# A change to a kernel

A Trainium2 kernel in raw Bass. Each change is traced through the code before it is run; then its result is given, and at the end why.

## The inputs

From the reference program:

~~~python
D_MODEL = 1024
BATCH = 1
SEQ = 1024
DEPTH = 1
DEC_BATCH = 1
DEC_SEQ = 512
PAST_LEN = 128
D_S5 = D_MODEL // 2
S5_GROUP = 16
S5_GROUPS = D_S5 // S5_GROUP
S5_STATE = 64
N_DIR = 2
D_CONV = D_MODEL // 2
CONV_WIDTH = 3
N_MEM = 256
XATTN_HEADS = 4
XATTN_HEAD_DIM = D_MODEL // XATTN_HEADS
D_FF = -(-8 * D_MODEL // (3 * 256)) * 256
N_GATES = 2
D_IN = D_S5 + 3 * D_CONV + N_GATES * D_MODEL
EPS = 1e-6
DT_MIN = 1e-3
DT_MAX = 1e-1
kernel_name = "hybrid_s5_shortconv_memxattn_encoder"
~~~

The reference program's inputs, by name, type and shape:

~~~text
x_prompt: float32 [1, 1024, 1024]
x_sample: float32 [1, 512, 1024]
mem_prompt: float32 [1, 256, 1024]
mem_sample: float32 [1, 256, 1024]
norm_mix_g: float32 [1, 1024]
w_in: float32 [1, 1024, 4096]
b_gate: float32 [1, 2048]
s5_a_re: float32 [1, 2, 32, 64]
s5_a_im: float32 [1, 2, 32, 64]
s5_log_dt: float32 [1, 2, 32]
s5_b_re: float32 [1, 2, 32, 64, 16]
s5_b_im: float32 [1, 2, 32, 64, 16]
s5_c_re: float32 [1, 2, 32, 16, 64]
s5_c_im: float32 [1, 2, 32, 16, 64]
s5_d: float32 [1, 512]
w_glu_a: float32 [1, 512, 1024]
w_glu_b: float32 [1, 512, 1024]
conv_w: float32 [1, 3, 512]
w_conv_out: float32 [1, 512, 1024]
w_o: float32 [1, 1024, 1024]
norm_xattn_g: float32 [1, 1024]
norm_mem_g: float32 [1, 1024]
w_q: float32 [1, 1024, 1024]
w_kv: float32 [1, 1024, 2048]
w_xo: float32 [1, 1024, 1024]
norm_ffn_g: float32 [1, 1024]
w_gate_up: float32 [1, 1024, 5632]
w_down: float32 [1, 2816, 1024]
norm_final_g: float32 [1024]
~~~

## The kernel

This version passes the check below. Parts that the changes do not touch are left out, as marked.

~~~python
import math
import concourse.bass as bass
from concourse import mybir
F32 = mybir.dt.float32
F32R = mybir.dt.float32r
I32 = mybir.dt.int32
ALU = mybir.AluOpType
ACT = mybir.ActivationFunctionType
AX = mybir.AxisListType
P = 128
D = 1024
KT = D // P
T_PROMPT, T_SAMPLE = 1024, 512
T = T_PROMPT + T_SAMPLE
BLK = 512
NB = T // BLK
NMEM = 256
M2 = 2 * NMEM
HEADS, HD = 4, 256
# ... lines 20 to 27 left out
C = 8
NC = T // C
NCP, NCS = T_PROMPT // C, T_SAMPLE // C
# ... lines 31 to 47 left out
RINGF, RAWS = 6, 3
G_STEPS = FT
# ... lines 50 to 55 stand in the diff
Y_SPLITS = (GROUPS // 4, 3 * GROUPS // 8, GROUPS // 2 - 1)
B11, T2, B21, T3, T1, T4, B22 = range(7)
STAGED = (T1, B11, T3, B22, T2, B21, T4)
OPIECES = (((0, 0, BLK, 0),), ((0, BLK, GRP, 0), (1, 0, 2 * BLK - GRP, GRP - BLK)), ((1, 2 * BLK - GRP, GRP, 0),))
# ... lines 60 to 81 left out
def build(nc, io, scratch):
# ... lines 83 to 102 left out
    rcol = keep("rcol", [4])
# ... lines 104 to 112 left out
    def at(name, kb, shape, dt=F32):
        assert w0 + kb * K + 4 * math.prod(shape) <= nc.sbuf_usable_end, name
        return nc.alloc_sbuf_tensor_at(name, [P] + shape, dt, offset=w0 + int(kb * K))
    MN = at("MN", 0, [2, KT, M2], F32R)
    MEM = at("MEM", 32, [KT, M2])
    XS = [at(f"XS{n}", kb, [T]) for n, kb in enumerate((48, 54, 36, 42))]
    SQ = at("SQ", 60, [2, T])
    ACC = at("ACC", 72, [T])
# ... lines 121 to 127 stand in the diff
    BX, BY, CX, CY, BBX, BBY = (at(n, 36 + 2 * i, [GROUPS, GP]) for i, n in
                                enumerate(("BX", "BY", "CX", "CY", "BBX", "BBY")))
# ... lines 130 to 135 left out
    UB = at("UB", 48, [2, C, NC])
# ... lines 137 to 139 left out
    TT = at("TT", 60.5, [2, BLK])
    COS = at("COS", 73, [2, T])
# ... lines 142 to 149 left out
    TG = at("TG", 73, [2, BLK])
# ... lines 151 to 159 left out
    ACC2 = at("ACC2", 82, [T])
    NT = at("NT", 88, [BLK])
# ... lines 162 to 170 stand in the diff
    YL = low("YL", 0, [HT, C, NC])
    WO += [low(f"WO{q}", 42 + 6 * q, [QUAD, 2, P]) for q in range(1, GROUPS // QUAD)]
# ... lines 173 to 178 left out
    EH = [low(f"EH{n}", kb, [BLK], F32R) for n, kb in enumerate(RINGS)]
    EL = [low(f"EL{n}", kb + 2, [BLK], F32R) for n, kb in enumerate(RINGS)]
    SW = [at(f"SW{n}", 48 + 2 * n, [BLK]) for n in range(4)]
# ... lines 182 to 194 left out
    SH = [at(f"SH{n}", 88.5 + 1.5 * n, [HB], F32R) for n in range(3)]
    XD = nc.dram_tensor("scratch_XD", (7, 2, P, HT, HB), F32).ap()
# ... lines 197 to 203 stand in the diff
    def S(name):
        if name not in sem:
            sem[name] = nc.alloc_semaphore(name)
        return sem[name]
# ... lines 208 to 211 left out
    res, evac = S("results"), S("evacuated")
    def loop(eng, times):
# ... lines 214 to 219 stand in the diff
        return slice(b * BLK, (b + 1) * BLK)
    def bank(q):
# ... lines 222 to 224 left out
    def states_of(g, slot, n, odd):
        pairs = slice((slot + 1 + odd) // 2, (slot + 1 + odd) // 2 + n // 2)
# ... lines 227 to 231 left out
    def yl_block(b):
        return YL[:, HT - 1, :, b * BLK // C:(b + 1) * BLK // C].rearrange("p t c -> p c t")
# ... lines 234 to 239 left out
    def gcol(g, b):
        return slice(g * GRP + b * HB, g * GRP + (b + 1) * HB)
    def acol(b):
        return slice(b * HB, (b + 1) * HB)
# ... lines 244 to 247 left out
    def operand(kind, rg, ru):
        gate, up = raw_tile(rg), raw_tile(ru)
        return (gate[:, 0:BLK], SW[1][:], gate[:, BLK:], SW[2][:], SW[0][:], up[:, BLK:], SW[3][:])[kind]
    def down_operand(m, rd):
        return RAW[(rd + m // 2) % RAWS][:, m % 2 * BLK:(m % 2 + 1) * BLK]
# ... lines 253 to 258 left out
    def _(sp):
        def weights(n, parity, i=0):
            if not (isinstance(i, int) and n + 2 * i < 2):
                sp.wait_ge(wlo, n - 1 + 2 * i)
# ... lines 263 to 273 stand in the diff
            sp.dma_start(dst[:], io[src]).then_inc(S("consts_in"), 16)
        sp.dma_start(s5d[0:GP, :], io["s5_d"]).then_inc(S("consts_in"), 16)
# ... lines 276 to 281 left out
        for j, name in enumerate(("a_re", "a_im", "log_dt")):
            sp.dma_start(PA[:, j, :], io[name]).then_inc(S("params_in"), 16)
        def store_values(half):
# ... lines 285 to 292 stand in the diff
                sp.wait_ge(evac, n - 2)
                sp.dma_start(KV_d[n - 3], KVS[:, (n - 3) % 2, :]).then_inc(S(f"kv_stored{(n - 3) % 2}"), 16)
# ... lines 295 to 300 left out
                store_values(0)
        store_values(1)
# ... lines 303 to 309 stand in the diff
        u_rows = U_d.rearrange("(g p) s c -> p s g c", p=GP)
        def load_v(it, par):
            g = bass.ds(2 * it, 2)
            sp.dma_start(VN[:, par], V_d[:, g, :, :].rearrange("p g d c -> p (g d) c")).then_inc(S(f"s5a_in{par}"), 16)
        def load_w(it, par):
            g = bass.ds(2 * it, 2)
            sp.dma_start(WK[:, par].rearrange("p (g d) c -> p g d c", d=2),
                         W_d[:, g, :].rearrange("p g (d c) -> p g d c", d=2)[:, :, :, 0:P]
# ... lines 318 to 323 stand in the diff
                for par in range(2):
                    sp.wait_ge(S(f"tables_stored{par}"), 2 * 4 * 32)
                sp.wait_ge(S("bb_stored"), 32)
                for par in range(2):
                    load_v(par, par)
# ... lines 329 to 340 stand in the diff
        def s5a_loads(it, par):
            sp.wait_ge(S("v_turned"), it + 1)
# ... lines 343 to 349 left out
        for par in range(2):
            s5a_loads(par, par)
        for par in range(2):
# ... lines 353 to 357 left out
        for par in range(2):
            store_lags(14 + par, par)
        for par in range(2):
# ... lines 361 to 379 left out
        sp.wait_ge(res, RES0["glu"])
# ... lines 381 to 386 left out
        def load_y(q):
            k, half = q // 2, q % 2
            sp.wait_ge(S(f"y_stored{q % 4}"), 16 * (q // 4 + 1))
            for g in range(4 * half, 4 * half + 4):
# ... lines 391 to 393 left out
        def glu_loads(j):
# ... lines 395 to 397 left out
            for dst, src in ((COL[b][:], CO_d[j]), (G2L[:, b], G_d[KT + j]), (G1L[:, b], G_d[j])):
# ... lines 399 to 405 left out
        for k in range(2):
            sp.dma_start(XR[:, k, :], io["xT"][k]).then_inc(S(f"xr_in{k}"), 16)
        def wo(i, more_x):
            for par in range(2):
                weights(SLOT0["wo"] + par + 2, par, i)
                if more_x:
                    sp.wait_ge(evac, RES0["wo"] + NB * (par + 1) + 2 * NB * i)
                    sp.dma_start(XR[:, par, :], tile_of(io["xT"], 2 * i + par + 2)).then_inc(S(f"xr_in{par}"), 16)
# ... lines 414 to 416 left out
        def queries(i):
            for par in range(2):
                weights(SLOT0["q"] + par + 2, par, i)
                sp.wait_ge(evac, RES0["q"] + NB * (par + 1) + 2 * NB * i)
                sp.dma_start(tile_of(Q_d, 2 * i + par), QS[:, par, :]).then_inc(S(f"q_stored{par}"), 16)
# ... lines 422 to 439 stand in the diff
        with nc.sync.Fori(1, 4) as i:
            queries(i)
        for par in range(2):
            sp.wait_ge(S(f"q_stored{par}"), 64)
        for n in range(2, HEADS * NB):
# ... lines 445 to 453 stand in the diff
        def raw_load(r, slot, used):
            if used is not None:
                sp.wait_ge(S("entry_lo"), used)
            sp.dma_start(raw_tile(r)[:], io["W_all"][slot]).then_inc(S(f"raw{r % RAWS}"), 16)
# ... lines 458 to 461 left out
        def y_store(k, g, c):
            sp.dma_start(io["yT"][k, :, c], HR[:, k, c]).then_inc(S("out_stored"), 16)
        for j in range(2, XO_SLOTS):
            xo_weights(j)
            if j == 8:
                sp.wait_ge(S("o_lo"), 2 * HEADS * NB)
                for r in range(3):
                    raw_load(r, FFN_W + r, None)
        for g in range(2):
# ... lines 471 to 473 left out
            for i in range(CHUNKS - 1):
# ... lines 475 to 480 left out
                if g and i >= SIDE:
                    sp.wait_ge(S("y_first"), i - SIDE + 1)
                    y_store(i - SIDE, 0, slice(0, GRP))
# ... lines 484 to 505 left out
    def _(pool):
# ... lines 507 to 511 left out
            then(nc.gpsimd.tensor_tensor(out, a, b, op))
        pool.wait_ge(S("consts_in"), 7 * 16)
# ... lines 514 to 520 stand in the diff
        T1, T2 = TX[:, 0:GD], TX[:, GD:2 * GD]
        plus, minus = sgn[:, 0:1], sgn[:, 1:2]
        step.up(nc.gpsimd.memset(PR[:, 0, :], 1.0))
        then(nc.gpsimd.memset(PI[:, 0, :], 0.0))
        for k in range(1, NPOW):
            tt(T1, PR[:, k - 1, :], AR, ALU.mult)
            tt(T2, PI[:, k - 1, :], AI, ALU.mult)
            tt(PR[:, k, :], T1, T2, ALU.subtract)
# ... lines 529 to 540 left out
        for d in range(2):
            if d:
                pool.wait_ge(S("bb_stored"), 16)
                pool.wait_ge(S("bc_in"), 96)
                for dst, src in ((CX, "CX"), (CY, "CY")):
                    pool.dma_start(dst[:], io[src][1]).then_inc(S("bc_in"), 16)
# ... lines 547 to 556 left out
            tt(BBY[:], BBY[:], bt, ALU.subtract)
            pool.dma_start(BB_d[d], BBX[:]).then_inc(S("bb_stored"), 16)
            if d == 0:
                for dst, src in ((BX, "BX"), (BY, "BY")):
                    pool.dma_start(dst[:], io[src][1]).then_inc(S("bc_in"), 16)
# ... lines 562 to 604 left out
    def _(pe):
        def product(out, w, x, first, last, onto=False):
            pe_mm = nc.tensor.matmul
            pe_mm(out, w[1], x[0], start=first, stop=False, skip_group_check=onto)
            pe_mm(out, w[0], x[1], start=False, stop=False, skip_group_check=onto)
            return pe_mm(out, w[0], x[0], start=False, stop=last, skip_group_check=onto)
# ... lines 611 to 614 left out
        def dense(q, i, each, par, tiles, ins):
            for r, (cols, b) in enumerate((t, b) for t in tiles for b in range(NB)):
                pe.wait_ge(evac, q + r - RING + 1 + each * i)
                for k, c in enumerate(cols):
                    last = product(bank(q + r)[:], wts(par, c), ins(k, b), k == 0, k == len(cols) - 1)
                last.then_inc(res, 1)
        def last_pair(name, norm):
# ... lines 622 to 626 left out
            for k in range(KT):
                for b in range(NB):
                    if k == 0:
                        pe.wait_ge(evac, q + b - RING + 1)
                    last = product(bank(q + b)[:], wts(1, k), xin(k, b), k == 0, k == KT - 1)
                    if k == KT - 1:
                        last.then_inc(res, 1)
# ... lines 634 to 643 left out
        def first_pair(name, ready, norm=None):
# ... lines 645 to 647 left out
            for k in range(KT):
                pe.wait_ge(*ready(k))
                for b in range(NB):
                    last = product(bank(q + b)[:], wts(0, k), xin(k, b), k == 0, k == KT - 1)
                    if k == KT - 1:
                        last.then_inc(res, 1)
# ... lines 654 to 657 left out
            for b in range(NB):
                pe.wait_ge(evac, q + b - RING + 1)
                for k in range(KT):
                    last = product(bank(q + b)[:], wts(1, k), xin(k, b), k == 0, k == KT - 1)
                last.then_inc(res, 1)
                if norm is not None and b == 0:
                    sums(norm, ACC2, range(2, NB))
        def first_half_pair(name, ready, ins):
# ... lines 666 to 668 left out
            for k in range(HT):
                if k < HT - 1:
                    pe.wait_ge(*ready(k, NB - 1 if name == "co" else 0))
                for n in range(2 * NB):
# ... lines 673 to 676 left out
                    last = product(bank(q + n)[:], wts(0, n // NB * HT + k), ins(k, n % NB), k == 0, k == HT - 1)
                    if k == HT - 1:
                        last.then_inc(res, 1)
# ... lines 680 to 691 left out
        def key(n):
# ... lines 693 to 695 left out
            for k in range(KT):
                if n == 0:
                    pe.wait_ge(S("mem_lo"), k + 1)
                last = product(key_bank(n)[:], wts(n % 2, k), (MN[:, 0, k, :], MN[:, 1, k, :]), k == 0, k == KT - 1)
            last.then_inc(res, 1)
        def value(half, j):
            par = j % 2
            pe.wait_ge(wlo, KT + 4 * half + j + 1)
            for m in range(M2 // P):
                rows = slice(m * P, (m + 1) * P)
                if half == 0 and j == 0:
                    pe.wait_ge(evac, KT - 3 + m)
                for kk in range(2):
                    k, cols = 2 * j + kk, slice(kk * BLK, (kk + 1) * BLK)
                    last = product(PS[4 * half + m][:], (MN[:, 0, k, rows], MN[:, 1, k, rows]),
                                   (WHI[:, par, cols], WLO[:, par, cols]), k == 0, k == KT - 1)
            last.then_inc(res, 1)
# ... lines 713 to 717 left out
        for m in range(M2 // P):
# ... lines 719 to 725 left out
        pe.wait_ge(S("mem_rms"), 2)
# ... lines 727 to 819 left out
        def scores(n):
            h, b = divmod(n, NB)
            if n == 1:
# ... lines 823 to 829 stand in the diff
                out = PS[2 * par + lt // 2][:, (lt % 2) * NMEM:(lt % 2 + 1) * NMEM]
                for k in range(2):
# ... lines 832 to 835 left out
        def turned(n):
            pe.wait_ge(S("probs"), 4 * (n + 1))
            if n:
                pe.wait_ge(S("pt_staged"), 2 * n)
            for m in range(2):
# ... lines 841 to 843 left out
                last.then_inc(S("p_turned"), 1)
        def weighted(n):
            h, b = divmod(n, NB)
# ... lines 847 to 856 stand in the diff
        def xo_part(j, b, ks):
            g = j // KT
            for k in ks:
                last = product(xo_bank(j, b), wts(j % 2, k), (ON[g][:, 0, k, acol(b)], ON[g][:, 1, k, acol(b)]),
                               k == 0, k == KT - 1)
            if k == KT - 1:
                last.then_inc(res, 1)
# ... lines 864 to 867 left out
        early = range(2 * (HEADS - 1))
        for n in range(HEADS * NB):
            turned(n)
            if n + 2 < HEADS * NB:
                scores(n + 2)
            else:
                if n == HEADS * NB - 2:
                    pe.wait_ge(wlo, SLOT0["xo"] + 1)
                    pe.wait_ge(S("o_lo"), 2 * NB * (HEADS - 1))
                    pe.wait_ge(S("exps"), 4 * (HEADS * NB - 1))
                xo_part(0, n - (HEADS * NB - 2), early)
            weighted(n)
        pe.wait_ge(S("exps"), 4 * HEADS * NB)
        pe.wait_ge(S("o_lo"), 2 * (HEADS * NB - 1))
        for b in range(2):
            xo_part(0, b, range(2 * (HEADS - 1), KT))
        for j in range(1, XO_SLOTS):
            if j == 2:
                pe.wait_ge(S("pt_staged"), 2 * HEADS * NB)
            if j == KT:
                pe.wait_ge(S("o_lo"), 2 * HEADS * NB)
# ... lines 889 to 900 left out
        def ffn_step(n, p, s, g, first=False, side=False):
            for j, (bk, op) in enumerate(PRODUCTS):
# ... lines 903 to 926 left out
                for a in range(HT):
                    last = product(PS[bk][:, 0:HB], factors((p + j) % RINGF, a), (XH[op][:, a, :], XL[op][:, a, :]),
                                   fresh and a == 0, a == HT - 1, not fresh)
                last.then_inc(S("products"), 1)
        def down(n, p, d):
            for m in range(4):
                pe.wait_ge(S("entry_lo"), n + m + 1)
                for k in range(2):
                    if m == 0:
                        pe.wait_ge(S("act_lo"), 4 * d + 2 * k + 2)
                    for r in range(4):
# ... lines 938 to 940 left out
                        last = product(PS[4 + r][:, 0:HB], factors((p + m) % RINGF, 2 * (r // 2) + k),
# ... lines 942 to 944 left out
        def last_down(n, p, d):
            for b in range(2):
                for m in range(4):
                    pe.wait_ge(S("entry_lo"), n + m + 1)
                    for e in range(2):
# ... lines 950 to 956 left out
                        for k in range(2):
                            pe.wait_ge(S("act_lo"), 4 * d + 2 * k + b + 1)
                            last = product(PS[2 + (idx + 2) % RING][:, 0:HB], factors((p + m) % RINGF, 2 * e + k),
# ... lines 960 to 989 left out
    def _(act):
        def copy(out, in_, scale=1.0):
            return nc.scalar.activation(out, in_, ACT.Copy, scale=scale)
        def hi(m, q, i=0, each=0, di=1):
            par = m % 2
            act.wait_ge(raw[par], 16 * (m // 2 + 1) + 16 * di * i)
            act.wait_ge(res, q + each * i)
            copy(WHI[:, par, :], WR[:, par, :]).then_inc(whi, 1)
# ... lines 998 to 1005 left out
        def mem_square(k):
            if k >= 2:
# ... lines 1008 to 1014 stand in the diff
            nc.scalar.activation(SQ[:, k % 2, :], XS[k % 4][:], ACT.Square).then_inc(S("x_sq"), 1)
        act.dma_start(gains[:], io["gains"]).then_inc(S("gains_in"), 16)
        act.wait_ge(raw[0], 16)
        copy(WHI[:, 0, :], WR[:, 0, :]).then_inc(whi, 1)
# ... lines 1019 to 1025 stand in the diff
        for k in range(4):
            mem_square(k)
# ... lines 1028 to 1031 left out
        act.wait_ge(S("consts_in"), 7 * 16)
        act.wait_ge(S("mem_sums"), 1)
# ... lines 1034 to 1043 stand in the diff
                nc.scalar.activation(PA[:, 10, :], PA[:, 10, :], ACT.Sin).then_inc(S("sines"), 1)
            if n == KT + 5:
# ... lines 1046 to 1058 stand in the diff
                    m = 3 * jj + part
                    hi(SLOT0["conv"] + m + 1, RES0["conv"] + NB * m, i, 6 * NB, 3)
                    if part == 1:
                        act.wait_ge(S("z"), NB * (jj + 1) + 2 * NB * i)
                        apart()
                        copy(XC[:], Z[:, 1:T + 2], convw[:, bass.ds(j, 1), 1:2].rearrange("p o a -> p (o a)")
                             ).then_inc(S("tap1"), 1)
                    if part == 2:
                        if jj == 1:
                            act.wait_ge(S("tables_made"), 32 * i)
                        for b in range(NB):
# ... lines 1070 to 1072 left out
                            copy(one(CIN, j)[:, 0, blk(b)], TT[:, n % 2, :]).then_inc(S("cin_hi"), 1)
# ... lines 1074 to 1076 left out
        def states_away(it, src, d, signal):
            src = src[:, 0:2 * NC].rearrange("p (g c) -> p g c", g=2)
            for slot, n, c in ((0, NCP, 0), (SLOT_S, NCS, NCP)):
                for odd in range(2):
                    dst = states_of(d * GROUPS + 2 * it, slot, n, odd)
                    copy(dst, src[:, :, c + odd:c + n:2]).then_inc(signal, 1)
        def s5a(i):
            for par in range(2):
# ... lines 1085 to 1087 left out
                    act.wait_ge(S("states_bwd"), it - 1)
                copy(VT[:, par, :], PS[par][:]).then_inc(S("v_staged"), 1)
# ... lines 1090 to 1096 stand in the diff
        def gate(i):
            for par in range(2):
                hi_pair("gate", i, NB, par)
                act.wait_ge(S("gate_stored"), 32 * i + 16 * par)
                copy(bcol[:, par:par + 1], bgate[:, bass.ds(2 * i + par, 1)]).then_inc(S("bias"), 1)
# ... lines 1102 to 1107 left out
        for par in range(2):
# ... lines 1109 to 1111 left out
        def y_split(k):
# ... lines 1113 to 1115 left out
            copy(y_part(0, k).rearrange("p (c t) -> p c t", t=C), YL[:, k].rearrange("p t c -> p c t")
                 ).then_inc(S("y_hi"), 1)
        for it in range(GROUPS // 2):
# ... lines 1119 to 1121 left out
            if it % 2:
                act.wait_ge(S("y_made"), it + 1)
                g = slice(QUAD * (it // 2), QUAD * (it // 2 + 1))
                act.dma_start(Y_d[:, g, :], U[:, g, :]).then_inc(S(f"y_stored{it // 2 % 4}"), 16)
            if it in Y_SPLITS:
                y_split(Y_SPLITS.index(it))
        act.wait_ge(S(f"y_in{HT - 1}"), 128)
        for b in range(NB):
            copy(y_block(y_part(0, HT - 1), b), yl_block(b)).then_inc(S("y_hi"), 1)
        def glu(i):
            for par in range(2):
# ... lines 1133 to 1137 left out
                if isinstance(i, int) and par:
                    act.wait_ge(res, RES0["glu"] + 6 * KT)
                for b in range(NB):
                    act.wait_ge(S("merged"), NB * par + b + 1 + 2 * NB * i)
                    apart()
                    copy(one(XN[:, 0], j)[:, blk(b)], SB[:, blk(b)]).then_inc(S("merged_hi"), 1)
# ... lines 1144 to 1168 left out
        def split_residual(name, norm):
            gain = gains[:, norm + 1, :]
            for k in range(KT):
                if k < KT - 1:
                    act.wait_ge(S("xn_free"), (KT - 1) * (norm - 1) + k + 1)
                else:
                    act.wait_ge(res, RES0[name] + NB * KT)
                    act.wait_ge(evac, RES0[name] + NB * KT)
                copy(XN[:, 0, k, :], HR[:, k, :], gain[:, k:k + 1]).then_inc(S("hn_hi"), 1)
# ... lines 1178 to 1187 left out
        nc.scalar.activation(rcol[:, 0:1], epsc[:], ACT.Exp)
# ... lines 1189 to 1198 left out
        softmax(1)
        for n in range(HEADS * NB):
# ... lines 1201 to 1212 stand in the diff
                act.wait_ge(S("att_out"), 2 * n + e + 1)
                for g, c0, c1, s0 in OPIECES[b]:
                    last = copy(ON[g][:, 0, 2 * h + e, c0:c1], PS[6 + e][:, s0:s0 + c1 - c0])
                last.then_inc(S("o_hi"), 1)
        def entry_hi(n, p, src):
            copy(EH[p][:], src).then_inc(S("entry_hi"), 1)
# ... lines 1219 to 1229 left out
        def act_hi(s, kk, b):
            act.wait_ge(S("acts"), 2 * s + b + 1)
            copy(AF[:, 0, kk, acol(b)], (UP1, UP2)[b][:]).then_inc(S("act_hi"), 1)
        def ffn_step(n, p, s, odd, rg, ru, follow, rd, ng, nu, i, fresh=False, side=None, roots=None, close=False):
            for j in range(7):
# ... lines 1235 to 1239 left out
                if j == 0:
                    if not (isinstance(s, int) and s == 0):
                        act.wait_ge(S("summed"), 5 * s - 3)
                    copy(S1T[:], PS[0][:, 0:HB]).then_inc(S("first_kept"), 1)
# ... lines 1244 to 1277 left out
        def staged_hi(a, m, f, made):
# ... lines 1279 to 1283 left out
            copy(SH[m % 3][:], SF[f][:]).then_inc(S("staged_hi"), 1)
# ... lines 1285 to 1297 left out
        def x_hi(j):
            act.wait_ge(S("x_made"), (1, 6, 7, 5, 3, 8, 4)[j])
            copy(XH[j][:], (XF[0], XF[1], XF[2], XF[3], XT1, XT4, XB22)[j][:]).then_inc(S("x_high"), 1)
# ... lines 1301 to 1315 left out
        for j in range(XO_SLOTS):
# ... lines 1317 to 1334 left out
            if j == 15:
                act.wait_ge(res, RES0["ffn"] - 2)
# ... lines 1337 to 1340 left out
        act.wait_ge(res, RES0["ffn"])
# ... lines 1342 to 1379 left out
    def _(dve):
# ... lines 1381 to 1384 left out
        V = nc.vector
# ... lines 1386 to 1390 left out
        def lo(m, di_i=0):
            par = m % 2
            dve.wait_ge(whi, m + 1 + di_i)
            V.tensor_tensor(WLO[:, par, :], WR[:, par, :], WHI[:, par, :].bitcast(F32), ALU.subtract
                            ).then_inc(wlo, 1)
        def rest(out, full, part):
            return V.tensor_tensor(out, full, part.bitcast(F32), ALU.subtract)
# ... lines 1398 to 1425 left out
        def parameters(part):
            if part == 0:
                dve.wait_ge(S("params_in"), 48)
                exp_range(DT)
            elif part == 1:
                exp_series(DT)
            elif part == 2:
# ... lines 1433 to 1441 left out
            elif part == 3:
                exp_range(AR)
            elif part == 4:
                exp_series(E)
            elif part == 5:
# ... lines 1447 to 1456 left out
            elif part == 6:
# ... lines 1458 to 1463 left out
                tt(X13, X13, X14, ALU.subtract)
# ... lines 1465 to 1472 left out
        def key_out(n):
            dve.wait_ge(res, n + 1)
            if n >= 2:
                dve.wait_ge(S(f"kv_stored{n % 2}"), 16 * (n // 2))
            V.tensor_tensor(KVS[:, n % 2, :], key_bank(n)[:], RM[:], ALU.mult).then_inc(evac, 1)
        def values_out(half):
            for m in range(M2 // P):
# ... lines 1480 to 1487 stand in the diff
                                   in1=XN[:, 0, k, :].bitcast(F32), op0=ALU.mult, op1=ALU.subtract
# ... lines 1489 to 1497 left out
        for k in range(KT):
            dve.wait_ge(S("mem_hi"), k + 1)
            V.scalar_tensor_tensor(out=MN[:, 1, k, :], in0=MEM[:, k, :], scalar=gains[:, 1, k:k + 1],
                                   in1=MN[:, 0, k, :].bitcast(F32), op0=ALU.mult, op1=ALU.subtract
# ... lines 1502 to 1510 left out
        newton(RM[:], PS[6][:], NT0).then_inc(S("mem_rms"), 1)
        dve.wait_ge(S("mem_rms"), 1)
        dve.wait_ge(S("mem_root"), 2)
        newton(rcol[:], PS[7][:, 0:4], NT0).then_inc(S("mem_rms"), 1)
        dve.wait_ge(S("mem_rms"), 2)
# ... lines 1516 to 1541 left out
        values_out(1)
        def take(q, i=0, each=0):
# ... lines 1544 to 1561 stand in the diff
        with loop(V, 2) as i:
            step.enter(i, 2)
            for jj in range(2):
# ... lines 1565 to 1572 left out
                for b in range(NB):
# ... lines 1574 to 1576 left out
                    V.tensor_tensor(Z[:, b * BLK + 1 + (b == 2):(b + 1) * BLK + 1 + (b == 2)], TT[:, b % 2, :],
# ... lines 1578 to 1588 left out
                def cin_lo(b):
                    n = NB * jj + b
                    dve.wait_ge(S("cin_hi"), n + 1 + 2 * NB * i)
                    rest(one(CIN, j)[:, 1, blk(b)], TT[:, n % 2, :], one(CIN, j)[:, 0, blk(b)]
# ... lines 1593 to 1606 left out
            step.leave(2)
        def conv_out(i):
# ... lines 1609 to 1615 stand in the diff
        dve.wait_ge(S("tables_made"), 32)
        for par in range(2):
            dve.wait_ge(S(f"tables_stored{par}"), 2 * 4 * 32)
        with loop(V, 2) as i:
            conv_out(i)
# ... lines 1621 to 1627 stand in the diff
                dve.wait_ge(S("lags"), it + 1)
                dve.wait_ge(S(f"lags_stored{par}"), 16 * i)
# ... lines 1630 to 1651 left out
        def advance(pair, step, both):
# ... lines 1653 to 1658 left out
            half = P // 2
# ... lines 1660 to 1662 left out
            scan.up(V.tensor_tensor(S2[0:half, 0:n, :], seqs(step, half, P), wide(LI, half, P), ALU.mult))
            scan.up(V.tensor_tensor(S2[half:P, 0:n, :], seqs(step, 0, half), wide(LI, 0, half), ALU.mult))
# ... lines 1665 to 1691 left out
        for k in range(HT - 1):
            dve.wait_ge(S("y_hi"), k + 1)
            V.tensor_tensor(y_part(1, k).rearrange("p (c t) -> p c t", t=C),
                            YL[:, k].rearrange("p t c -> p c t"),
                            y_part(0, k).rearrange("p (c t) -> p c t", t=C).bitcast(F32), ALU.subtract
                            ).then_inc(S("y_lo"), 1)
        for b in range(NB):
            dve.wait_ge(S("y_hi"), HT + b)
            V.tensor_tensor(y_block(y_part(1, HT - 1), b), yl_block(b),
                            y_block(y_part(0, HT - 1), b).bitcast(F32), ALU.subtract).then_inc(S("y_lo"), 1)
        def glu(i):
            for par in range(2):
# ... lines 1704 to 1709 left out
                def merged_lo(b):
                    n = NB * par + b
                    dve.wait_ge(S("merged_hi"), n + 1 + 2 * NB * i)
                    rest(one(XN[:, 1], j)[:, blk(b)], SB[:, blk(b)], one(XN[:, 0], j)[:, blk(b)]
# ... lines 1714 to 1737 left out
        def residual(name, norm, first):
# ... lines 1739 to 1761 left out
            def split(k):
                dve.wait_ge(S("hn_hi"), KT * (norm - 1) + k + 1)
                V.scalar_tensor_tensor(out=XN[:, 1, k, :], in0=HR[:, k, :], scalar=gains[:, norm + 1, k:k + 1],
                                       in1=XN[:, 0, k, :].bitcast(F32), op0=ALU.mult, op1=ALU.subtract
# ... lines 1766 to 1781 left out
        def queries(i, par):
            dve.wait_ge(S(f"q_stored{par}"), 16 * i)
# ... lines 1784 to 1793 left out
        def maxima(n):
            par = n % 2
            for half in range(2):
                dve.wait_ge(S("scores"), 2 * n + half + 1)
                lts = slice(2 * half, 2 * half + 2)
                then(V.reduce_max(smx[:, par, lts], PS[2 * par + half][:].rearrange("p (l m) -> p l m", l=2), AX.X))
# ... lines 1800 to 1807 left out
        for n in range(2):
            maxima(n)
# ... lines 1810 to 1821 stand in the diff
                dve.wait_ge(S("o_hi"), 2 * n + e + 1)
                for g, c0, c1, s0 in OPIECES[b]:
                    last = rest(ON[g][:, 1, 2 * h + e, c0:c1], PS[6 + e][:, s0:s0 + c1 - c0],
                                ON[g][:, 0, 2 * h + e, c0:c1])
                last.then_inc(S("o_lo"), 1)
            if n + 2 < HEADS * NB:
                probs(n + 2)
            if n == HEADS * NB - 3:
                lo(SLOT0["xo"] + 1)
        def entry_lo(n, p, src):
            dve.wait_ge(S("entry_hi"), n + 1)
            V.tensor_tensor(EL[p][:], src, EH[p][:].bitcast(F32), ALU.subtract).then_inc(S("entry_lo"), 1)
        def combine_two(s, rg, ru, i):
            gate, up = raw_tile(rg), raw_tile(ru)
            dve.wait_ge(S(f"raw{ru % RAWS}"), raw_count(ru, i))
            V.tensor_tensor(SW[0][:], up[:, 0:BLK], up[:, BLK:], ALU.add).then_inc(S("combined"), 1)
            dve.wait_ge(S(f"raw{rg % RAWS}"), raw_count(rg, i))
            dve.wait_ge(S("combined"), 4 * s + 1)
            V.tensor_tensor(SW[1][:], SW[0][:], gate[:, 0:BLK], ALU.subtract).then_inc(S("combined"), 1)
        def combine_rest(s, rg, ru):
            gate, up = raw_tile(rg), raw_tile(ru)
            V.tensor_tensor(SW[2][:], gate[:, 0:BLK], up[:, 0:BLK], ALU.subtract).then_inc(S("combined"), 1)
            dve.wait_ge(S("combined"), 4 * s + 2)
            V.tensor_tensor(SW[3][:], gate[:, BLK:], SW[1][:], ALU.subtract).then_inc(S("combined"), 1)
# ... lines 1846 to 1856 left out
        def gated_lo(s, kk, b):
            dve.wait_ge(S("act_hi"), 2 * s + b + 1)
            rest(AF[:, 1, kk, acol(b)], (UP1, UP2)[b][:], AF[:, 0, kk, acol(b)]).then_inc(S("act_lo"), 1)
# ... lines 1860 to 1940 left out
        def normed(out, half, b):
            for a in range(HT):
                last = tile_normed(out[:, a, :], half * HT + a, gcol(0, b))
# ... lines 1944 to 1946 left out
        def x_lo(j):
            dve.wait_ge(S("x_high"), j + 1)
            rest(XL[j][:], (XF[0], XF[1], XF[2], XF[3], XT1, XT4, XB22)[j][:], XH[j][:]).then_inc(S("x_ready"), 1)
# ... lines 1950 to 1962 left out
        def staged_lo(a, m, f):
            dve.wait_ge(S("staged_hi"), 7 * a + m + 1)
            rest(SL[f][:], SF[f][:], SH[m % 3][:]).then_inc(S("staged_lo"), 1)
# ... lines 1966 to 1972 left out
        def stage_part(a, slot):
# ... lines 1974 to 1978 left out
            if slot == 1:
                made(a, 2)
                stored(a - 1, 6)
                stage_mix(2, 1, 0, ALU.subtract)
                stored(a - 1, 3)
                stage_tile(3, HT + a, 1)
            if slot == 2:
                made(a, 4)
                stage_mix(1, 3, 1, ALU.subtract)
# ... lines 1988 to 1999 left out
            if slot == 5:
                made(a, 7)
                stored(a, 0)
                stage_mix(2, 0, 4, ALU.subtract)
# ... lines 2004 to 2011 left out
        for j in range(XO_SLOTS):
# ... lines 2013 to 2024 left out
            if j == 11:
                dve.wait_ge(S("x_made"), 2)
                mixed(XT1, XT4, XF[B11], ALU.subtract)
                normed(XB22, 1, 1)
            if j == 12:
                dve.wait_ge(S("x_made"), 4)
                mixed(XF[T3], XB22, XT4, ALU.subtract)
# ... lines 2032 to 2037 left out
            if j == 14:
                dve.wait_ge(S("x_made"), 7)
                mixed(XT4, XF[B21], XF[T2], ALU.subtract)
# ... lines 2041 to 2051 left out
            for b in range(2):
                dve.wait_ge(res, RES0["xo"] + 2 * j + b + 1)
# ... lines 2054 to 2112 left out
def kernel(**inputs):
# ... lines 2114 to 2121 left out
    values = a["w_kv"][0][:, D:].reshape(4, 2, P, 2, BLK).transpose(3, 0, 2, 1, 4).reshape(KT, P, SLOTW)
# ... lines 2123 to 2144 left out
    half = np.where(np.arange(P) < P // 2, -1.0, 1.0)
    arrays = {
        "W_all": stream,
        "xT": np.concatenate([a["x_prompt"][0].T, a["x_sample"][0].T], 1).reshape(KT, P, T),
        "memT": np.concatenate([a["mem_prompt"][0].T, a["mem_sample"][0].T], 1).reshape(KT, P, M2)
# ... lines 2150 to 2162 left out
    io = {}
    for name, v in arrays.items():
        arrays[name] = np.ascontiguousarray(v)
        io[name] = nc.dram_tensor(name, v.shape, F32, kind="ExternalInput").ap()
    io["yT"] = nc.dram_tensor("yT", (KT, P, T), F32, kind="ExternalOutput").ap()
# ... lines 2168 to 2175 left out
~~~

## The check

Each version is built for the chip and then run in the instruction-level simulator with its race detector on. The run must end, and the outputs must be finite and agree with the reference within bounds. A version can fail by a data race, a semaphore race, a deadlock, NaN or inf, wrong values, a read of memory that it has not written, or a refusal by the build. The simulator fills memory that was never written with NaN and refuses most reads of bytes that still belong to an earlier tile.

## Change 1, to the kernel above

~~~diff
--- before.py
+++ after.py
@@ -50,6 +50,7 @@
 G_ENTRIES, G_RAWS = 7 * FT + 4 * CHUNKS, 6 * CHUNKS
 PAIR0 = 14
 SIDE = 2
+LAST_ROUND = [NB * h + b for h in range(HEADS) for b in (NB - 2, NB - 1)]
 STAGE0 = SIDE
 FFN_W = SLOT0["xo"] + KT
 XO_SLOTS = 2 * KT
@@ -121,7 +122,7 @@
     MACC = at("MACC", 78, [M2])
     MSQ = at("MSQ", 80, [2, M2])
     KVS = at("KVS", 32, [2, M2])
-    VVS = at("VVS", 78, [4, M2])
+    VVH, VVL = at("VVH", 78, [4, M2], F32R), at("VVL", 48, [4, M2], F32R)
     RM = at("RM", 84, [M2])
     NT0 = at("NT0", 86, [BLK])
     PA = at("PA", 88, [16, GD])
@@ -162,9 +163,9 @@
     QS = at("QS", 66, [2, T])
     XR = at("XR", 66, [2, T])
     KL = at("KL", 48, [2, 2, M2])
-    VL = at("VL", 56, [2, 2, 4, P])
+    VU = at("VU", 56, [2, 2, 2, 2, P], F32R)
     PB = at("PB", 64, [2, 4, NMEM])
-    PT = at("PT", 72, [2, 2, BLK])
+    PT = at("PT", 72, [2, 2, BLK], F32R)
     QL = at("QL", 80, [2, 2, BLK])
     def low(name, kb, shape, dt=F32):
         return nc.alloc_sbuf_tensor_at(name, [P] + shape, dt, offset=base + int(kb * K))
@@ -197,7 +198,8 @@
     U_d, CO_d, G_d, V_d, W_d, BB_d, L_d, M_d, Y_d, KV_d, Q_d = (
         scratch[k] for k in ("U", "CO", "G", "V", "W", "BB", "L", "M", "Y", "KV", "Q"))
     K_d = KV_d[0:KT]
-    VV_d = KV_d[KT:2 * KT].rearrange("e p (m d) -> e p m d", d=P)
+    VV_d = [v.rearrange("e p (m d) -> e p m d", d=P) for v in
+            (KV_d[KT:2 * KT], nc.dram_tensor("scratch_VR", (KT, P, M2), F32).ap())]
     X_SLOT = {3: 0, 4: 1, 5: 2, 7: 3, 8: 4, 9: 5, 10: 6, 11: 7}
     PS = [nc.alloc_psum_tensor(f"bank{i}", [P, BLK], F32) for i in range(8)]
     sem = {}
@@ -214,6 +216,8 @@
         return eng.Fori(0, times)
     block = nc.Block()
     block.__enter__()
+    def mem_in(j):
+        return S(f"mem_in{j}" if j < 2 else f"tile_in{j}")
     def zcols(b):
         return slice(b * BLK + (b == 2), (b + 1) * BLK + (b == 2))
     def blk(b):
@@ -263,11 +267,11 @@
             sp.dma_start(WR[:, parity, :], tile_of(io["W_all"], n + 2 * i)).then_inc(raw[parity], 16)
         weights(0, 0)
         for k in range(0, KT, 2):
-            sp.dma_start(MEM[:, k:k + 2, :], io["memT"][:, k:k + 2, :]).then_inc(S(f"mem_in{k // 2}"), 16)
+            sp.dma_start(MEM[:, k:k + 2, :], io["memT"][:, k:k + 2, :]).then_inc(mem_in(k // 2), 16)
         weights(1, 1)
         weights(2, 0)
         def x_load(k):
-            sp.dma_start(XS[k % 4][:], io["xT"][k]).then_inc(S(f"x_in{k % 4}"), 16)
+            sp.dma_start(XS[k % 4][:], io["xT"][k]).then_inc(S(f"tile_in{k % 4}"), 16)
         x_load(0)
         for dst, src in ((ones, "ones"), (epsc, "eps"), (sgn, "sgn"), (ident, "ident"),
                          (bgate, "bgate"), (convw, "convw")):
@@ -285,8 +289,10 @@
             for m in range(M2 // P):
                 n = KT + 4 * half + m
                 sp.wait_ge(evac, n + 1)
-                sp.dma_start(VV_d[4 * half:4 * half + 4, :, m, :].rearrange("e p d -> p e d"),
-                             VVS[:, m, :].rearrange("p (e d) -> p e d", d=P)).then_inc(S(f"kv_stored{n % 2}"), 16)
+                for to, part in zip(VV_d, (VVH, VVL)):
+                    sp.dma_start(to[4 * half:4 * half + 4, :, m, :].rearrange("e p d -> p e d"),
+                                 part[:, m, :].bitcast(F32).rearrange("p (e d) -> p e d", d=P)
+                                 ).then_inc(S(f"kv_stored{n % 2}"), 16)
         for n in range(2, 2 * KT):
             weights(n + 2, n % 2)
             if 0 <= n - 3 < KT:
@@ -303,7 +309,7 @@
         for j in range(4):
             weights(SLOT0["u"] + j + 2, j % 2)
             sp.wait_ge(evac, RES0["u"] + NB * (j + 1))
-            sp.dma_start(U_d[j * P:(j + 1) * P], UB[:, j % 2]).then_inc(S(f"u_stored{j % 2}"), 16)
+            sp.dma_start(U_d[j * P:(j + 1) * P], UB[:, j % 2]).then_inc(S(f"mix_stored{j % 2}"), 16)
         with loop(nc.sync, 6) as i:
             for par in range(2):
                 weights(SLOT0["conv"] + par + 2, par, i)
@@ -318,6 +324,8 @@
                          ).then_inc(S(f"s5a_in{par}"), 16)
             sp.dma_start(BBL[:, par].rearrange("p (d g) c -> p d g c", d=2),
                          BB_d[:, :, g, :].rearrange("d p g c -> p d g c")).then_inc(S(f"s5a_in{par}"), 16)
+        for par in range(2):
+            sp.wait_ge(S(f"mix_stored{par}"), 32)
         for j in range(4):
             weights(SLOT0["co"] + j + 2, j % 2)
             if j == 2:
@@ -329,12 +337,10 @@
                     load_w(par, par)
             for e in range(2):
                 sp.wait_ge(evac, RES0["co"] + 6 * j + 3 * (e + 1))
-                sp.dma_start(CO_d[2 * j + e], COS[:, e, :]).then_inc(S(f"co_stored{e}"), 16)
+                sp.dma_start(CO_d[2 * j + e], COS[:, e, :]).then_inc(S(f"mix_stored{e}"), 16)
             if j == 0:
                 sp.wait_ge(S("cin_lo"), NB * HT)
                 sp.wait_ge(S("tables_made"), 32)
-                for par in range(2):
-                    sp.wait_ge(S(f"u_stored{par}"), 32)
             if j < 2:
                 for s in range(4 * j, 4 * j + 4):
                     sp.dma_start(U[GP * s:GP * (s + 1)], u_rows[:, s]).then_inc(S("u_in"), 16)
@@ -422,18 +428,23 @@
         def load_memory(h):
             sp.dma_start(KL[:, h % 2], K_d[2 * h:2 * h + 2].rearrange("e p m -> p e m")
                          ).then_inc(S(f"memory_in{h % 2}"), 16)
-            sp.dma_start(VL[:, h % 2], VV_d[2 * h:2 * h + 2].rearrange("e p m d -> p e m d")
-                         ).then_inc(S(f"memory_in{h % 2}"), 16)
+        def load_values(u):
+            h, m = u // 2, slice(u % 2 * 2, u % 2 * 2 + 2)
+            for part in range(2):
+                sp.dma_start(VU[:, u % 2, part].bitcast(F32),
+                             VV_d[part][2 * h:2 * h + 2, :, m, :].rearrange("e p m d -> p e m d")
+                             ).then_inc(S(f"values_in{u % 2}"), 16)
         def load_queries(n):
             h, b = divmod(n, NB)
             sp.dma_start(QL[:, n % 2], Q_d[2 * h:2 * h + 2, :, blk(b)].rearrange("e p t -> p e t")
                          ).then_inc(S(f"queries_in{n % 2}"), 16)
         queries(0)
         for par in range(2):
-            sp.wait_ge(S(f"kv_stored{par}"), 128)
+            sp.wait_ge(S(f"kv_stored{par}"), 192)
             sp.wait_ge(S(f"q_stored{par}"), 16)
         for n in range(2):
             load_memory(n)
+            load_values(n)
         sp.wait_ge(S("rms"), 2 * NB)
         for n in range(2):
             load_queries(n)
@@ -445,9 +456,13 @@
             h, b = divmod(n, NB)
             sp.wait_ge(S("scores"), 2 * (n - 1))
             load_queries(n)
-            if b == 0 and h >= 2:
-                sp.wait_ge(S("att_out"), 2 * NB * (h - 1))
-                load_memory(h)
+            if b == 1 and 1 <= h < HEADS - 1:
+                load_memory(h + 1)
+            if n - 4 in LAST_ROUND[:-2]:
+                sp.wait_ge(S("att_out"), 2 * (n - 3))
+                load_values(LAST_ROUND.index(n - 4) + 2)
+        sp.wait_ge(S("att_out"), 2 * (LAST_ROUND[-3] + 1))
+        load_values(2 * HEADS - 1)
         def xo_weights(j):
             sp.wait_ge(wlo, SLOT0["xo"] + j - 1)
             sp.dma_start(WR[:, j % 2, :], io["W_all"][SLOT0["xo"] + j % KT]).then_inc(raw[j % 2], 16)
@@ -514,7 +529,7 @@
         pool.wait_ge(S("params_made"), 1)
         pool.wait_ge(S("rms"), NB)
         for par in range(2):
-            pool.wait_ge(S(f"kv_stored{par}"), 128)
+            pool.wait_ge(S(f"kv_stored{par}"), 192)
         for dst, src in ((BX, "BX"), (BY, "BY"), (CX, "CX"), (CY, "CY")):
             pool.dma_start(dst[:], io[src][0]).then_inc(S("bc_in"), 16)
         AR, AI, CR, CI, CIS = (PA[:, j, :] for j in (3, 4, 5, 6, 7))
@@ -823,7 +838,7 @@
                 pe.wait_ge(evac, RES0["xo"])
             par, mem = n % 2, slice(b * BLK // T_PROMPT * NMEM, (b * BLK // T_PROMPT + 1) * NMEM)
             pe.wait_ge(S(f"queries_in{par}"), 16 * (n // 2 + 1))
-            pe.wait_ge(S(f"memory_in{h % 2}"), 32 * (h // 2 + 1))
+            pe.wait_ge(S(f"memory_in{h % 2}"), 16 * (h // 2 + 1))
             if n >= 2:
                 pe.wait_ge(S("exps"), 4 * (n - 1))
             for lt in range(4):
@@ -847,10 +862,12 @@
             pe.wait_ge(S("pt_staged"), 2 * (n + 1))
             if n:
                 pe.wait_ge(S("o_lo"), 2 * n)
+            u = 2 * h + b * BLK // T_PROMPT
+            pe.wait_ge(S(f"values_in{u % 2}"), 32 * (u // 2 + 1))
             for e in range(2):
                 for m in range(2):
-                    last = nc.tensor.matmul(PS[6 + e][:], VL[:, h % 2, e, 2 * (b * BLK // T_PROMPT) + m, :],
-                                            PT[:, n % 2, m, :], start=m == 0, stop=m == 1)
+                    last = product(PS[6 + e][:], (VU[:, u % 2, 0, e, m, :], VU[:, u % 2, 1, e, m, :]),
+                                   (PT[:, 0, m, :], PT[:, 1, m, :]), m == 0, m == 1)
                 last.then_inc(S("att_out"), 1)
         scores(0)
         scores(1)
@@ -1008,7 +1025,7 @@
                 act.wait_ge(S("mem_acc"), k - 1)
             nc.scalar.activation(MSQ[:, k % 2, :], MEM[:, k, :], ACT.Square).then_inc(S("mem_sq"), 1)
         def x_tile(k):
-            act.wait_ge(S(f"x_in{k % 4}"), 16 * (k // 4 + 1))
+            act.wait_ge(S(f"tile_in{k % 4}"), 16 * (k // 4 + 1 + k % 4 // 2))
             copy(XN[:, 0, k, :], XS[k % 4][:], gains[:, 0, k:k + 1]).then_inc(S("x_hi"), 1)
             if k >= 2:
                 act.wait_ge(S("x_acc"), k - 1)
@@ -1019,7 +1036,7 @@
         act.wait_ge(S("gains_in"), 16)
         for k in range(KT):
             if k % 2 == 0:
-                act.wait_ge(S(f"mem_in{k // 2}"), 16)
+                act.wait_ge(mem_in(k // 2), 16)
             copy(MN[:, 0, k, :], MEM[:, k, :], gains[:, 1, k:k + 1]).then_inc(S("mem_hi"), 1)
         act.wait_ge(raw[1], 16)
         copy(WHI[:, 1, :], WR[:, 1, :]).then_inc(whi, 1)
@@ -1034,10 +1051,21 @@
         root(RM[:], PS[6][:]).then_inc(S("mem_root"), 1)
         act.wait_ge(S("mem_sums"), 2)
         root(rcol[:], PS[7][:, 0:4]).then_inc(S("mem_root"), 1)
+        def values_hi(half):
+            act.wait_ge(res, KT + 4 * (half + 1))
+            act.wait_ge(evac, KT)
+            act.wait_ge(S("mem_rms"), 2)
+            for m in range(M2 // P):
+                n = KT + 4 * half + m
+                if half:
+                    act.wait_ge(S(f"kv_stored{n % 2}"), 16 * (KT // 2 + 4))
+                copy(VVH[:, m, :], PS[4 * half + m][:], rcol[:, m:m + 1]).then_inc(S("mem_hi"), 1)
         for n in range(3, 2 * KT):
             hi(n + 1, n)
             if n in X_SLOT:
                 x_tile(X_SLOT[n])
+            if n == KT + 4:
+                values_hi(0)
             if n == KT + 4:
                 act.wait_ge(S("angles"), 2)
                 nc.scalar.activation(PA[:, 9, :], PA[:, 9, :], ACT.Sin).then_inc(S("sines"), 1)
@@ -1046,13 +1074,14 @@
                 for b in range(NB):
                     act.wait_ge(S("sums"), b + 1)
                     root(RB[:, blk(b)], PS[b][:]).then_inc(S("root"), 1)
+        values_hi(1)
         def hi_pair(name, i, each, par):
             hi(SLOT0[name] + par + 1, RES0[name] + each * par, i, 2 * each)
         for j in range(4):
             hi(SLOT0["u"] + j + 1, RES0["u"] + NB * j)
         with loop(nc.scalar, 2) as i:
             for par in range(2):
-                act.wait_ge(S(f"kv_stored{par}"), 128 * i)
+                act.wait_ge(S(f"kv_stored{par}"), 192 * i)
             for jj in range(2):
                 j = 2 * i + jj
                 for part in range(3):
@@ -1090,7 +1119,7 @@
                 act.wait_ge(S("states_fwd"), it + 1)
                 apart()
                 states_away(it, PS[2 + par], 0, S("h_fwd"))
-        act.wait_ge(S("co_stored0"), 64)
+        act.wait_ge(S("mix_stored0"), 96)
         s5a(0)
         with nc.scalar.Fori(1, 8) as i:
             s5a(i)
@@ -1201,12 +1230,13 @@
             h, b = divmod(n, NB)
             if n == HEADS * NB - 2:
                 hi(SLOT0["xo"] + 1, RES0["xo"])
-            act.wait_ge(S("p_turned"), 2 * n + 2)
-            if n >= 2:
-                act.wait_ge(S("att_out"), 2 * (n - 1))
-            if n == 0:
-                act.wait_ge(S("q_stored1"), 64)
-            copy(PT[:, n % 2, 1, :], PS[5][:]).then_inc(S("pt_staged"), 1)
+            if n:
+                act.wait_ge(S("att_out"), 2 * n)
+            for m in range(2):
+                act.wait_ge(S("p_turned"), 2 * n + m + 1)
+                if n == m == 0:
+                    act.wait_ge(S("q_stored1"), 64)
+                copy(PT[:, 0, m, :], PS[4 + m][:]).then_inc(S("pt_hi"), 1)
             if n + 2 < HEADS * NB:
                 softmax(n + 2)
             for e in range(2):
@@ -1480,8 +1510,11 @@
                 n = KT + 4 * half + m
                 dve.wait_ge(res, KT + 4 * (half + 1))
                 if half:
-                    dve.wait_ge(S(f"kv_stored{n % 2}"), 16 * (KT // 2 + 2))
-                V.tensor_scalar(VVS[:, m, :], PS[4 * half + m][:], rcol[:, m:m + 1], None, ALU.mult).then_inc(evac, 1)
+                    dve.wait_ge(S(f"kv_stored{n % 2}"), 16 * (KT // 2 + 4))
+                dve.wait_ge(S("mem_hi"), KT + 4 * half + m + 1)
+                V.scalar_tensor_tensor(out=VVL[:, m, :], in0=PS[4 * half + m][:], scalar=rcol[:, m:m + 1],
+                                       in1=VVH[:, m, :].bitcast(F32), op0=ALU.mult, op1=ALU.subtract
+                                       ).then_inc(evac, 1)
         def x_tile(k):
             dve.wait_ge(S("x_hi"), k + 1)
             V.scalar_tensor_tensor(out=XN[:, 1, k, :], in0=XS[k % 4][:], scalar=gains[:, 0, k:k + 1],
@@ -1544,18 +1577,18 @@
             dve.wait_ge(res, q + 1 + each * i)
             return bank(q)[:]
         for par in range(2):
-            dve.wait_ge(S(f"kv_stored{par}"), 128)
+            dve.wait_ge(S(f"kv_stored{par}"), 192)
         for j in range(4):
             lo(SLOT0["u"] + j + 1)
             if j >= 2:
-                dve.wait_ge(S(f"u_stored{j % 2}"), 16)
+                dve.wait_ge(S(f"mix_stored{j % 2}"), 16)
             for b in range(NB):
                 src = take(RES0["u"] + NB * j + b)
                 V.tensor_tensor(UB[:, j % 2, :, b * 64:(b + 1) * 64].rearrange("p s c -> p c s"),
                                 src.rearrange("p (c s) -> p c s", s=C),
                                 RB[:, blk(b)].rearrange("p (c s) -> p c s", s=C), ALU.mult).then_inc(evac, 1)
         for par in range(2):
-            dve.wait_ge(S(f"u_stored{par}"), 32)
+            dve.wait_ge(S(f"mix_stored{par}"), 32)
         for col in (0, T_PROMPT + 1, T + 2):
             step.up(V.memset(Z[:, col:col + 1], 0.0))
         dve.wait_ge(step.sem, step.n)
@@ -1609,7 +1642,7 @@
             for par in range(2):
                 lo(SLOT0["co"] + par + 1, 2 * i)
                 for e in range(2):
-                    dve.wait_ge(S(f"co_stored{e}"), 32 * i + 16 * par)
+                    dve.wait_ge(S(f"mix_stored{e}"), 32 + 32 * i + 16 * par)
                     for b in range(NB):
                         V.tensor_copy(COS[:, e, blk(b)], take(RES0["co"] + 6 * par + 3 * e + b, i, 12)
                                       ).then_inc(evac, 1)
@@ -1621,7 +1654,7 @@
         for slot in (0, SLOT_S):
             then(V.memset(H[:, slot // 2, :, 0], 0.0))
         for e in range(2):
-            dve.wait_ge(S(f"co_stored{e}"), 64)
+            dve.wait_ge(S(f"mix_stored{e}"), 96)
         def s5a(i):
             for par in range(2):
                 it = 2 * i + par
@@ -1810,12 +1843,13 @@
             probs(n)
         for n in range(HEADS * NB):
             h, b = divmod(n, NB)
-            dve.wait_ge(S("p_turned"), 2 * n + 1)
-            if n >= 2:
-                dve.wait_ge(S("att_out"), 2 * (n - 1))
-            if n == 0:
-                dve.wait_ge(S("q_stored1"), 64)
-            V.tensor_copy(PT[:, n % 2, 0, :], PS[4][:]).then_inc(S("pt_staged"), 1)
+            if n:
+                dve.wait_ge(S("att_out"), 2 * n)
+            for m in range(2):
+                dve.wait_ge(S("pt_hi"), 2 * n + m + 1)
+                if n == m == 0:
+                    dve.wait_ge(S("q_stored1"), 64)
+                rest(PT[:, 1, m, :], PS[4 + m][:], PT[:, 0, m, :]).then_inc(S("pt_staged"), 1)
             if n + 2 < HEADS * NB:
                 maxima(n + 2)
             for e in range(2):
~~~

### Trace

**Step 1. Inventory, in diff order.**
- `LAST_ROUND`: with NB = 3 and HEADS = 4 it is [1,2,4,5,7,8,10,11].
- VVS becomes VVH (78–86 KiB) and VVL (48–56 KiB), both F32R.
- VL becomes VU (56–64, F32R). PT (72–80) becomes F32R, its first index now hi/lo.
- `VV_d` becomes a list of two DRAM regions, one of them the new scratch_VR.
- `mem_in(j)`: j = 2, 3 use tile_in2/3, which x loads also use.
- store_values issues two DMAs per m on kv_stored; totals go from 128 to 192.
- u_stored and co_stored merge into mix_stored, with thresholds raised by 32. The SP wait for 32 moves before the co loop.
- load_memory loads keys only. load_values(u) is new and uses values_in0/1.
- PE: memory_in is counted by 16, a values_in wait is added, and `weighted` uses three-term products.
- ACT: values_hi, tile_in thresholds, and the pt_hi copies of PS[4] and PS[5].
- DVE: VVL residual, PT residual, pt_staged twice per round.

**Step 2. tile_in.** SP puts 16 on tile_in2 for MEM tiles 4,5 and 16 on tile_in3 for tiles 6,7. The x wait is `16 * (k // 4 + 1 + k % 4 // 2)`: k=0 16, k=2 32, k=3 32, k=6 48, k=7 48. These counts match. Could x_load(2) meet the memory wait of 16? XS[2] is at 36–42, over MEM tiles 2..4, and XS[3] at 42–48 covers tiles 5..7. Those loads must follow the ACT reads of those tiles, which follow the memory waits. The issuing lines are left out; the overlap already forces that order in the passing code.

**Step 3. kv_stored.** Per parity, the keys give 4·16 = 64, half 0 gives two m × two DMAs = 64 (128), and half 1 gives 64 more (192). The half-1 waits are `16 * (KT // 2 + 4)` = 128 on both ACT and DVE. Could a half-1 store help reach 128? SP issues the first only after evac 13, which DVE raises after waiting for that parity at 128 and for mem_hi 13. For parity 1 the first half-1 store needs evac 14, again after its own 128. So 128 means that everything earlier has landed. SP, Pool and DVE wait for 192, and ACT for 192·i; all agree.

**Step 4. VVH bytes.** 78–86 covers MACC (78), MSQ (80–84) and RM (84–86). ACT now writes VVH[3] over RM, which DVE reads in key_out. `act.wait_ge(evac, KT)` holds until the eighth key is out. MACC and MSQ are consumed before mem_sums, and mem_rms 2 lies after that. It also makes rcol final before ACT uses it as a scale. NT0 begins at 86 and is untouched.

**Step 5. VVL bytes.** 4·512·4 = 8 KiB at 48–56, over XS[0] (48–54) and 2 KiB of XS[1]. Last readers are x tiles 4 and 5: ACT at n = 8 and 9, with their squares, before values_hi(0) at n = 12. DVE waits for mem_hi 9 before its first VVL write, so the ACT reads are done. DVE's own x_tile(5) must precede values_out(0) in its program; those loop lines are left out. The next printed user is UB at 48–60, written by DVE after both kv_stored reach 192.

**Step 6. values_hi and banks.** ACT copies PS[m], then raises mem_hi to 8+m+1; DVE waits for that and reads the same bank. While DVE reads PS[0], ACT reads PS[1], so the banks differ. mem_hi runs 8 → 12 → 16, and DVE asks for 9..12 and 13..16. evac comes after both reads, so PE's evac waits cover ACT too. `scalar_tensor_tensor` has one PSUM tensor input and a [P,1] scalar, which is legal.

**Step 7. Can values_hi form a cycle?** values_hi(0) follows hi(13,12), which needs weights 13 loaded. SP loads them at n = 11 once wlo reaches 12. value(0,3) needs wlo 12 as well, so DVE has passed lo(11) before its value output can start. SP's store_values(0) needs evac 9, hence weights 13 and x tile 7 already issued; its loop index is left out. The sines wait stands after values_hi(0), and values_hi(0) waits only for res, evac 8 and mem_rms. No printed line closes a cycle. values_hi(1) needs res 16 and stores already released.

**Step 8. mix_stored.** The u stores give 32 per parity. DVE at j = 2, 3 waits for 16, then for 32. SP's new wait for 32 precedes any co store. For co j = 0..3, DVE waits for 32, 48, 64, 80, the last three values each meaning that the previous store from COS[e] landed. The end is 32+64 = 96, as ACT and DVE wait. U_d reads follow SP's wait for 32, so the removed u_stored wait is replaced. Whether a hidden line still names an old semaphore cannot be seen.

**Step 9. Key loads.** load_memory(2) comes at n = 4 after scores ≥ 6, meaning rounds 0..2 have finished with KL[0]. load_memory(3) comes at n = 7 after scores ≥ 12, rounds 0..5. scores(6) wants memory_in0 32 and scores(9) memory_in1 32. Both are supplied, and no earlier wait for 16 remains open.

**Step 10. Value loads.** u = 2h + (b==2). Rounds 0,1 use u=0, round 2 u=1, rounds 3,4 u=2, round 11 u=7. SP:
- n=5 waits att_out 4, loads u=2.
- n=6 waits 6, loads u=3.
- n=8 waits 10, loads u=4.
- n=9 waits 12, loads u=5.
- n=11 waits 16, loads u=6.
- After the loop: 2·(8+1) = 18, loads u=7.

Each wait is exactly the last round of the slot's previous user. values_in thresholds are 32·(u//2+1) with two DMAs each; u=7 needs 128 = 4 loads · 32. Rows `u % 2 * 2` select memory tiles 0,1 or 2,3, matching the old index.

**Step 11. Does SP's att_out wait starve queries?** At n = 5 queries 5 are issued before the wait, and PE reaches att_out 4 in iteration 1. Queries 6 are first needed in iteration 4, and SP's n = 6 needs only scores 10 (iteration 2). At n = 11, queries 11 are issued first, PE uses them in iteration 9, and att_out 16 comes in iteration 7. No cycle forms.

**Step 12. PT.** It is now single-buffered. ACT and DVE wait for att_out 2n before writing round n, and weighted(n−1) raises it to 2n. ACT waits for p_turned 2n+m+1 and raises pt_hi. DVE waits for the same count, reads PS[4+m] and raises pt_staged to 2n+2; PE asks 2(n+1). PE's next transposes wait for pt_staged 2n, which follows both readers. In round 0, 72–78 overlaps QS[1], and both engines wait for q_stored1 64.

**Step 13. Operands.** VU and PT are both F32R: stationary 128×128, moving 512, output one bank. Start is on m=0's first term, stop on m=1's last. VU bits come by DMA from tiles written as F32R by ACT and DVE, so they are rounded already. The bitcast is the same size. The Trainium skill does not say how a builder treats DMA-filled F32R operands, which leaves a small risk. The hi/lo split keeps accuracy near fp32.

**Step 14. Weighing.** Nothing printed fails. The riskiest new access is ACT's write of VVH[3] over RM, closed by `act.wait_ge(evac, KT)`. Next is the VU reload, closed by `sp.wait_ge(S("att_out"), 2 * (n - 3))`. What remains open is the order of hidden SP and DVE lines around values_out(0). The forecast is that the version passes.

Verdict before the run: it passes the check (chance of passing: 82 in 100).

### Result

The version passed the check.

## Why change 1 passed

A near version failed with a data race:

~~~text
RaceCondition: Single-core race (core 0)
WRITE(PT_137) without proper synchronization with prior op READ(QS_132) that updates q_stored1 to 64, but this WRITE only waited on q_stored1 >= 48. The prior op is SDMA packets on HWDGE queue of SP (qSPDynamicHW) engines 0,1,2,3,4,5,6,7,8,9,10,11,12,13,14,15 (#327 on engine 0).
Prior Instruction I-794 :  SP DMACopy out=[dt.float32@scratch_Q_set:R[SP_tmp_792][[1536, 128], [1, 1536]], R64[SP_bcreg1_lo:SP_bcreg1_hi]] in=[dt.float32@QS_132_set+1536:[[3072, 128], [1, 1536]], R64[SP_bcreg1_lo:SP_bcreg1_hi]] queue=qSPDynamicHW mode=Copy oob_is_err=True cce_op=AluOpType.bypass single_packet=False ant_dge_precooked=True  update:S[q_stored1]+=16
[cut]
~~~

From that version to this one:

~~~diff
--- before.py
+++ after.py
@@ -1235,6 +1235,6 @@
             for m in range(2):
                 act.wait_ge(S("p_turned"), 2 * n + m + 1)
-                if n == 0:
-                    act.wait_ge(S(f"q_stored{m}"), 64)
+                if n == m == 0:
+                    act.wait_ge(S("q_stored1"), 64)
                 copy(PT[:, 0, m, :], PS[4 + m][:]).then_inc(S("pt_hi"), 1)
             if n + 2 < HEADS * NB:
@@ -1848,6 +1848,6 @@
             for m in range(2):
                 dve.wait_ge(S("pt_hi"), 2 * n + m + 1)
-                if n == 0:
-                    dve.wait_ge(S(f"q_stored{m}"), 64)
+                if n == m == 0:
+                    dve.wait_ge(S("q_stored1"), 64)
                 rest(PT[:, 1, m, :], PS[4 + m][:], PT[:, 0, m, :]).then_inc(S("pt_staged"), 1)
             if n + 2 < HEADS * NB:
~~~

The easiest break is round 0 of the staging. `QS` sits at 66 KiB as `[2, T]`, so `QS[1]` fills 72–78 KiB. `PT` starts at 72 with 2 KiB tiles: `PT[0,0]` at 72–74, `PT[0,1]` at 74–76, `PT[1,0]` at 76–78, `PT[1,1]` at 78–80. Both m = 0 writes, ACT's high part and DVE's residual, therefore fall on `QS[1]`, which SP stores to `Q_d` under `q_stored1`. Four stores bring it to 64.

The passing lines `if n == m == 0:` with `wait_ge(S("q_stored1"), 64)` stand before each engine's first `PT` write, and the m = 1 writes follow that wait on the same queue.

The near version waited on `q_stored{m}`, so m = 0 waited for `q_stored0`, the store of `QS[0]` at 66–72, and `q_stored1` was asked for only before m = 1. The message says the same: WRITE(PT_137) against READ(QS_132), which updates q_stored1 to 64, while only 48 had been waited for. The message as printed does not name the writing instruction; likely it is an m = 0 write of ACT or DVE. Both lacked the wait. The rule comes from the message, and the DMA page agrees: only the full increment shows that a DMA has finished.

On a chip. No chip run of this version is shown, and a pass in the simulator leaves that open.

The trace in hindsight. The forecast was right. Step 12 decided it: "72–78 overlaps QS[1], and both engines wait for q_stored1 64". It did not split the tiles by m, so it did not show that m = 0 is where the wait must stand. The recount of steps 2, 3, 8, 9 and 10 agrees with the code: tile_in 16/32/48, kv_stored 64/128/192, mix_stored 32 to 96, att_out 4, 6, 10, 12, 16, 18. The result settles for the simulator the doubts resting on left-out lines or a guess: DVE's `x_tile(5)` before `values_out(0)` in step 5, the `store_values(0)` index in step 7, old semaphore names in step 8, and DMA-filled F32R operands in step 13.

To carry over. When a buffer laid over another is re-laid or its first writes are re-ordered, compute the bytes of each sub-tile and check that the waits before the first write cover the last use of the old tile on those bytes, not of the one with the matching index.
